# A change to a kernel

A Trainium2 kernel in Tile. Each change is traced through the code before it is run; then its result is given, and at the end why.

## The inputs

From the reference program:

~~~python
D_MODEL = 1024
BATCH = 1
SEQ = 512
DEPTH = 2
A_HEADS = 4
A_HEAD_DIM = 256
A_WIDTH = A_HEADS * A_HEAD_DIM
A_CHUNK = 64
CONV_WIDTH = 4
B_GROUPS = 4
B_GROUP_DIM = 256
B_WIDTH = B_GROUPS * B_GROUP_DIM
POOL_WINDOWS = (2, 4, 8, 16)
C_HEADS = 16
C_HEAD_DIM = 64
C_WIDTH = C_HEADS * C_HEAD_DIM
KV_RANK = 256
IDX_HEADS = 4
IDX_DIM = 64
TOP_K_MAX = 256
Q_BLOCK = 128
NUM_BUCKETS = 32
MAX_DISTANCE = 128
EPS = 1e-6
N_EVEN = (DEPTH + 1) // 2
N_ODD = DEPTH // 2
EVEN_SPLITS = (A_WIDTH, A_WIDTH, A_WIDTH, A_WIDTH, A_WIDTH, 2 * A_HEADS, B_WIDTH, B_WIDTH)
EVEN_IN = sum(EVEN_SPLITS)
ODD_SPLITS = (C_WIDTH, KV_RANK, IDX_HEADS * IDX_DIM, IDX_DIM, IDX_HEADS, C_WIDTH)
ODD_IN = sum(ODD_SPLITS)
kernel_name = 'hybrid_mlstm_pool_dsa_gated'
_drawn_inputs = setup_inputs
def setup_inputs(seed: int = 0) -> dict:
    key = jax.random.key(seed)
    ks = jax.random.split(key, 20)
    nrm = jax.random.normal
    f32 = jnp.float32
    b_i = 0.1 * nrm(ks[4], (N_EVEN, A_HEADS), f32)
    b_f = jnp.linspace(3.0, 6.0, A_HEADS, dtype=f32)[None] + 0.1 * nrm(ks[5], (N_EVEN, A_HEADS), f32)
    return {
        'x': nrm(ks[0], (BATCH, SEQ, D_MODEL), f32),
        'e_norm': 1.0 + 0.02 * nrm(ks[1], (N_EVEN, D_MODEL), f32),
        'e_w_in': nrm(ks[2], (N_EVEN, D_MODEL, EVEN_IN), f32) * D_MODEL ** -0.5,
        'e_conv': nrm(ks[3], (N_EVEN, CONV_WIDTH, 2 * A_WIDTH), f32) * CONV_WIDTH ** -0.5,
        'e_b_if': jnp.concatenate([b_i, b_f], axis=-1),
        'e_g_head': 1.0 + 0.02 * nrm(ks[6], (N_EVEN, A_HEADS, A_HEAD_DIM), f32),
        'e_w_pool': nrm(ks[7], (N_EVEN, B_GROUPS, B_GROUP_DIM, B_GROUP_DIM), f32) * B_GROUP_DIM ** -0.5,
        'e_s_pool': 1.0 + 0.02 * nrm(ks[8], (N_EVEN, B_WIDTH), f32),
        'e_w_out': nrm(ks[9], (N_EVEN, A_WIDTH + B_WIDTH, D_MODEL), f32) * (A_WIDTH + B_WIDTH) ** -0.5,
        'o_norm': 1.0 + 0.02 * nrm(ks[10], (N_ODD, D_MODEL), f32),
        'o_w_in': nrm(ks[11], (N_ODD, D_MODEL, ODD_IN), f32) * D_MODEL ** -0.5,
        'o_g_kv': 1.0 + 0.02 * nrm(ks[12], (N_ODD, KV_RANK), f32),
        'o_w_uk': nrm(ks[13], (N_ODD, KV_RANK, C_WIDTH), f32) * KV_RANK ** -0.5,
        'o_w_uv': nrm(ks[14], (N_ODD, KV_RANK, C_WIDTH), f32) * KV_RANK ** -0.5,
        'o_g_q': 1.0 + 0.02 * nrm(ks[15], (N_ODD, C_HEAD_DIM), f32),
        'o_g_k': 1.0 + 0.02 * nrm(ks[16], (N_ODD, C_HEAD_DIM), f32),
        'o_w_out': nrm(ks[17], (N_ODD, C_WIDTH, D_MODEL), f32) * C_WIDTH ** -0.5,
        'rel_bias': 0.5 * nrm(ks[18], (NUM_BUCKETS, C_HEADS), f32),
    }
def setup_inputs(seed=0):
    import zlib
    import numpy as np
    out = dict(_drawn_inputs(seed))
    spreads = {}
    factors = {'e_norm': 2.727,
     'e_g_head': 5.667,
     'e_s_pool': 6.663,
     'o_norm': 5.295,
     'o_g_kv': 8.0,
     'o_g_q': 8.0,
     'o_g_k': 8.0}
    for name, (base, spread) in spreads.items():
        noise = np.random.default_rng([zlib.crc32(name.encode()), seed]).standard_normal(out[name].shape)
        drawn = base * np.exp(spread * noise) if base else spread * noise
        out[name] = __import__('jax').numpy.asarray(drawn.astype(out[name].dtype))
    for name, factor in factors.items():
        out[name] = (out[name] * factor).astype(out[name].dtype)
    return out
~~~

## The kernel

This version passes the check below.

~~~python
import math
from contextlib import ExitStack
import concourse.bass as bass
import concourse.tile as tile
from concourse import mybir
from concourse._compat import with_exitstack
F32 = mybir.dt.float32
F32R = mybir.dt.float32r
AF = mybir.ActivationFunctionType
ALU = mybir.AluOpType
AX = mybir.AxisListType
S = 512
D = 1024
NT = 4
NK = 8
EPS = 1e-6
BIG = 1e30
MARK = -3e38
O_IDENT, O_TRI, O_SMASK, O_TMASK, O_RC, O_SEL = 0, 128, 256, 384, 896, 912
N_CONST = 912 + 512
def shape_constants():
    import numpy as np
    c = np.zeros((128, N_CONST), np.float32)
    i = np.arange(128)
    c[:, O_IDENT:O_IDENT + 128] = np.eye(128)
    c[:, O_TRI:O_TRI + 128] = i[:, None] <= i[None, :]
    c[:, O_SMASK:O_SMASK + 128] = np.where(i[:, None] <= i[None, :], 0.0, -BIG)
    c[:, O_TMASK + 384:O_TMASK + 512] = np.where(i[:, None] >= i[None, :], 0.0, -BIG)
    c[:, O_RC:O_RC + 16] = 1.0 / np.arange(1, 17)
    for h in range(4):
        c[h, O_SEL + h * 128:O_SEL + (h + 1) * 128] = -1.0
    dist = np.maximum(255 - np.arange(384), 0)
    large = 16 + (np.log(np.maximum(dist, 1) / 16.0) / math.log(8.0) * 16).astype(np.int32)
    bucket = np.where(dist < 16, dist, np.minimum(large, 31))
    onehot = np.zeros((32, 384), np.float32)
    onehot[bucket, np.arange(384)] = 1.0
    return c, onehot
@with_exitstack
def trunk(ctx: ExitStack, tc: tile.TileContext, a: dict, out: bass.AP):
    nc = tc.nc
    V, A, G, T = nc.vector, nc.scalar, nc.gpsimd, nc.tensor
    per = ctx.enter_context(tc.tile_pool(name="per", bufs=1))
    wp = ctx.enter_context(tc.tile_pool(name="wp", bufs=3))
    sm = ctx.enter_context(tc.tile_pool(name="sm", bufs=2))
    PSUM = bass.MemoryType.PSUM
    ps = {}
    ps_pools = ExitStack()
    def psum_pools(**banks):
        ps_pools.close()
        ps.clear()
        for n, b in banks.items():
            ps[n] = ps_pools.enter_context(tc.tile_pool(name="ps_" + n, bufs=b, space=PSUM))
    ctx.callback(ps_pools.close)
    psum_pools(mm=4, bg=4)
    def bank(n):
        return ps[n].tile([128, 512], F32, name=n)
    def mm():
        return bank("mm")
    dr = ctx.enter_context(tc.tile_pool(name="dr", bufs=1, space=bass.MemoryType.DRAM))
    def bg():
        return bank("bg")
    cst = per.tile([128, N_CONST], F32, name="cst")
    nc.sync.dma_start(cst, a["consts"])
    ident = cst[:, O_IDENT:O_IDENT + 128]
    tri = cst[:, O_TRI:O_TRI + 128]
    smask = cst[:, O_SMASK:O_SMASK + 128]
    tmask = cst[:, O_TMASK:O_TMASK + 512]
    rc = cst[:, O_RC:O_RC + 16]
    def bcast_rows(name, n):
        t = per.tile([128, n], F32, name="b_" + name)
        src = a[name]
        G.dma_start(t, bass.AP(tensor=src.tensor, offset=src.offset, ap=[[0, 128], [1, n]]))
        return t
    def load_small(name, shape):
        t = per.tile(shape, F32, name="s_" + name)
        G.dma_start(t, a[name])
        return t
    norm_pool = ExitStack()
    nm = norm_pool.enter_context(tc.tile_pool(name="nm", bufs=1))
    g_bc = nm.tile([128, D], F32, name="g_bc")
    def load_g(name):
        src = a[name]
        nc.sync.dma_start(g_bc, bass.AP(tensor=src.tensor, offset=src.offset, ap=[[0, 128], [1, D]]))
    ones = per.tile([128, 128], F32, name="ones")
    V.memset(ones, 1.0)
    mhalf = per.tile([128, 16], F32, name="mhalf")
    V.memset(mhalf, -0.5)
    def sub_f32r(dst, src, h):
        V.tensor_tensor(dst, src, h.bitcast(F32), op=ALU.subtract)
    def split(h, l, src):
        A.copy(h, src)
        sub_f32r(l, src, h)
    def inv_rms(dst, ss, n):
        V.tensor_scalar(ss, ss, EPS, None, op0=ALU.add)
        G.tensor_tensor(dst, ss, mhalf[:, :n], op=ALU.pow)
    def wtile(shape, loads):
        n = math.prod(shape)
        raw = wp.tile([128, 1024], F32, name="raw")
        wh = wp.tile([128, 1024], F32R, name="wh")
        wl = wp.tile([128, 1024], F32R, name="wl")
        def view(t):
            t = t[:, :n]
            if len(shape) == 2:
                t = t.rearrange("p (x y) -> p x y", x=shape[0])
            return t
        for sl, src in loads:
            nc.sync.dma_start(view(raw)[:, sl[0], sl[1]], src)
        split(wh[:, :n], wl[:, :n], raw[:, :n])
        return view(wh), view(wl)
    ALL = slice(None)
    def wrows(w, r0, nk, c0, n):
        return w[r0:r0 + 128 * nk, c0:c0 + n].rearrange("(k p) c -> p k c", p=128)
    def dense_tok(act, ks, cols, evac, groups=(range(NT),), alloc=None):
        n = sum(x[2] for x in cols)
        step = min(1024 // n, len(ks))
        ws = {}
        for tts in groups:
            acc = {t: alloc(t) if alloc else mm() for t in tts}
            for k0 in range(0, len(ks), step):
                kk = ks[k0:k0 + step]
                if k0 not in ws:
                    loads, off = [], 0
                    for w, c0, m in cols:
                        loads.append(((ALL, slice(off, off + m)), wrows(w, 128 * kk[0], len(kk), c0, m)))
                        off += m
                    ws[k0] = wtile([len(kk), n], loads)
                wh, wl = ws[k0]
                for t in tts:
                    for j, k in enumerate(kk):
                        ah, al = act(k)
                        ts = slice(128 * t, 128 * t + 128)
                        first, last = (k0 + j == 0), (k0 + j == len(ks) - 1)
                        T.matmul(acc[t][:, :n], ah[:, ts], wh[:, j], start=first, stop=False)
                        T.matmul(acc[t][:, :n], ah[:, ts], wl[:, j], start=False, stop=False)
                        T.matmul(acc[t][:, :n], al[:, ts], wh[:, j], start=False, stop=last)
                    if k0 + step >= len(ks):
                        evac(t, acc[t])
    def dense_ch(act, cols, evac):
        loads, off = [], 0
        for w, c0, m in cols:
            loads.append(((ALL, slice(off, off + m)), wrows(w, 0, NK, c0, m)))
            off += m
        wh, wl = wtile([NK, 128], loads)
        ps = mm()
        for k in range(NK):
            ah, al = act(k)
            T.matmul(ps, wh[:, k], ah, start=(k == 0), stop=False)
            T.matmul(ps, wh[:, k], al, start=False, stop=False)
            T.matmul(ps, wl[:, k], ah, start=False, stop=(k == NK - 1))
        evac(ps)
    y_h = per.tile([128, 8, S], F32R, name="y_h")
    y_l = per.tile([128, 8, S], F32R, name="y_l")
    xn_h = per.tile([128, NK, S], F32R, name="xn_h")
    xn_l = per.tile([128, NK, S], F32R, name="xn_l")
    xn = lambda k: (xn_h[:, k], xn_l[:, k])
    def norm_tile(x, t):
        xs = nm.tile([128, D], F32, name="n_xs")
        ss = sm.tile([128, 1], F32, name="n_ss")
        r = sm.tile([128, 1], F32, name="n_r")
        A.activation(xs, x, AF.Square, scale=1.0 / 32, accum_out=ss)
        inv_rms(r, ss, 1)
        V.scalar_tensor_tensor(xs, x, r, g_bc, op0=ALU.mult, op1=ALU.mult)
        ts = slice(128 * t, 128 * t + 128)
        for k0 in (0, 4):
            pt = bg().rearrange("p (a b) -> p a b", a=4)
            for k in range(4):
                T.transpose(pt[:, k], xs[:, 128 * (k0 + k):128 * (k0 + k + 1)], ident)
            split(xn_h[:, k0:k0 + 4, ts], xn_l[:, k0:k0 + 4, ts], pt)
    xv = a["x"].rearrange("b (t p) c -> p (b t) c", p=128)
    load_g("e_norm")
    with tc.tile_pool(name="xt", bufs=4) as xp:
        for t in range(NT):
            xt = xp.tile([128, D], F32, name="xt")
            nc.sync.dma_start(xt, xv[:, t])
            norm_tile(xt, t)
    x_mid = dr.tile([NT, 128, D], F32, name="x_mid")
    x_one = dr.tile([NT, 128, D], F32, name="x_one")
    lines = dr.tile([16, 128, 384], F32, name="lines")
    def bias_lines():
        with tc.tile_pool(name="pr", bufs=1) as pr_:
            rb = pr_.tile([32, 16], F32, name="rb")
            rb31 = pr_.tile([32, 16], F32, name="rb31")
            oneh = pr_.tile([32, 384], F32, name="oneh")
            G.dma_start(rb, a["rel_bias"])
            G.dma_start(oneh, a["onehot"])
            src = a["rel_bias"]
            G.dma_start(rb31, bass.AP(tensor=src.tensor, offset=src.offset + 31 * 16, ap=[[0, 32], [1, 16]]))
            V.tensor_tensor(rb, rb, rb31, op=ALU.subtract)
            p = bg()
            T.matmul(p[0:16, 0:384], rb, oneh, start=True, stop=True)
            lsb = pr_.tile([16, 384], F32, name="lsb")
            A.copy(lsb, p[0:16, 0:384])
            G.dma_start(lines, lsb[:, None, :].to_broadcast([16, 128, 384]))
    w_in, w_out = a["e_w_in"], a["e_w_out"]
    with ExitStack() as l0:
        pv = l0.enter_context(tc.tile_pool(name="pv", bufs=1))
        bif = bcast_rows("e_b_if", 8)
        conv = load_small("conv", [128, 16, 4])
        spool = load_small("spool", [128, 8])
        v_h = pv.tile([128, NT, 2, 258], F32R, name="v_h")
        v_l = pv.tile([128, NT, 2, 258], F32R, name="v_l")
        zb4 = pv.tile([128, NT, 2, 2], F32, name="zb4")
        V.memset(zb4, 0.0)
        V.memset(zb4[:, :, :, 0], 1.0)
        A.copy(v_h[:, :, :, 256:258], zb4)
        V.memset(zb4[:, :, :, 0], 0.0)
        V.tensor_copy(v_l[:, :, :, 256:258], zb4)
        gt = pv.tile([128, NT, 8], F32, name="gt")
        a_tok = pv.tile([128, NT, 4], F32, name="a_tok")
        e_negm = pv.tile([128, NT, 4], F32, name="e_negm")
        m_row = pv.tile([4, S], F32, name="m_row")
        def tok_v(h, with_gates=False):
            e = h % 2
            def ev(t, ps):
                split(v_h[:, t, e, 0:256], v_l[:, t, e, 0:256], ps[:, 0:256])
                if with_gates:
                    V.tensor_tensor(gt[:, t], ps[:, 256:264], bif, op=ALU.add)
            dense_tok(xn, range(NK), [(w_in, 2048 + 256 * h, 256)] + ([(w_in, 5120, 8)] if with_gates else []), ev)
        def gate_chain():
            with tc.tile_pool(name="pg", bufs=1) as pg:
                f = gt[:, :, 4:8]
                nf = pg.tile([128, NT, 4], F32, name="nf")
                lf = pg.tile([128, NT, 4], F32, name="lf")
                V.scalar_tensor_tensor(nf, f, -1.0, f, op0=ALU.mult, op1=ALU.min)
                A.activation(nf, nf, AF.Exp)
                A.activation(nf, nf, AF.Ln, bias=ones[:, 0:1])
                V.scalar_tensor_tensor(lf, f, 0.0, nf, op0=ALU.min, op1=ALU.subtract)
                pb = bg()
                for t in range(NT):
                    o = pb[:, 4 * t:4 * t + 4]
                    for j in range(t + 1):
                        T.matmul(o, tri if j == t else ones, lf[:, j], start=(j == 0), stop=(j == t))
                b = pg.tile([128, NT, 4], F32, name="b_cum")
                V.tensor_copy(b, pb[:, 0:16].rearrange("p (t h) -> p t h", t=NT))
                V.tensor_tensor(a_tok, gt[:, :, 0:4], b, op=ALU.subtract)
                pa = bg()
                for t in range(NT):
                    T.transpose(pa[0:4, 128 * t:128 * t + 128], a_tok[:, t], ident)
                a_row = pg.tile([4, S], F32, name="a_row")
                V.tensor_copy(a_row, pa[0:4, :])
                V.tensor_tensor_scan(m_row, a_row, a_row, 0.0, ALU.max, ALU.max)
                pm = bg()
                for t in range(NT):
                    T.transpose(pm[:, 4 * t:4 * t + 4], m_row[:, 128 * t:128 * t + 128], ident[0:4, 0:4])
                V.tensor_tensor(b, b, pm[:, 0:16].rearrange("p (t h) -> p t h", t=NT), op=ALU.add)
                A.activation(e_negm, b, AF.Exp, scale=-1.0)
        tok_v(0, True)
        tok_v(1)
        gate_chain()
        bias_lines()
        with tc.tile_pool(name="p0b", bufs=2) as pb_:
            ub = [pb_.tile([128, 16 + S], F32, name=f"ub{i}", bufs=1) for i in range(2)]
            for i in range(2):
                V.memset(ub[i][:, 0:16], 0.0)
            for g in range(4):
                win = 2 << g
                pl_h = pb_.tile([128, 2, S], F32R, name="pl_h")
                pl_l = pb_.tile([128, 2, S], F32R, name="pl_l")
                for c in range(2):
                    u = ub[c]
                    def ev_u(ps):
                        A.copy(u[:, 16:], ps)
                        s, d = u, 1
                        while d < win:
                            s2 = pb_.tile([128, 16 + S], F32, name="ws", bufs=3)
                            G.tensor_tensor(s2[:, 2 * d - 1:], s[:, 2 * d - 1:], s[:, d - 1:16 + S - d], op=ALU.add)
                            s, d = s2, 2 * d
                        pl = pb_.tile([128, S], F32, name="pl")
                        V.scalar_tensor_tensor(pl, s[:, 16:], 1.0 / win, u[:, 16:], op0=ALU.mult, op1=ALU.subtract)
                        n = win - 1
                        tmp = pb_.tile([128, 16], F32, name="pfix")
                        G.tensor_tensor(tmp[:, :n], s[:, 16:16 + n], rc[:, :n], op=ALU.mult)
                        G.tensor_tensor(pl[:, :n], tmp[:, :n], u[:, 16:16 + n], op=ALU.subtract)
                        split(pl_h[:, c], pl_l[:, c], pl)
                    dense_ch(xn, [(w_in, 5128 + 256 * g + 128 * c, 128)], ev_u)
                sz = pb_.tile([128, 2, S], F32, name="sz")
                for c in range(2):
                    dense_ch(xn, [(w_in, 6152 + 256 * g + 128 * c, 128)],
                             lambda ps: A.activation(sz[:, c], ps, AF.Silu))
                wh, wl = wtile([2, 256], [((ALL, ALL), a["e_w_pool"][g].rearrange("(k p) c -> p k c", p=128))])
                for c in range(2):
                    p = bg()
                    cs = slice(128 * c, 128 * c + 128)
                    for k in range(2):
                        T.matmul(p, wh[:, k, cs], pl_h[:, k], start=(k == 0), stop=False)
                        T.matmul(p, wh[:, k, cs], pl_l[:, k], start=False, stop=False)
                        T.matmul(p, wl[:, k, cs], pl_h[:, k], start=False, stop=(k == 1))
                    yb = pb_.tile([128, S], F32, name="yb")
                    V.scalar_tensor_tensor(yb, p, spool[:, 2 * g + c:2 * g + c + 1], sz[:, c],
                                           op0=ALU.mult, op1=ALU.mult)
                    split(y_h[:, 2 * g + c], y_l[:, 2 * g + c], yb)
        with ExitStack() as la:
            p0 = la.enter_context(tc.tile_pool(name="p0a", bufs=1))
            t0 = la.enter_context(tc.tile_pool(name="t0a", bufs=2))
            gz, so, qT, kT, W = {}, {}, {}, {}, {}
            def tok_o(pr):
                so[pr] = p0.tile([128, NT, 512], F32, name="so")
                dense_tok(xn, range(NK), [(w_in, 3072 + 512 * pr, 512)],
                          lambda t, ps: A.activation(so[pr][:, t], ps, AF.Sigmoid))
            def tok_z(pr):
                gz[pr] = p0.tile([128, NT, 512], F32, name="gz")
                gh = p0.tile([128, 512], F32, name="gh")
                src = a["e_g_head"]
                G.dma_start(gh, bass.AP(tensor=src.tensor, offset=src.offset + 512 * pr, ap=[[0, 128], [1, 512]]))
                def ev(t, ps):
                    A.activation(gz[pr][:, t], ps, AF.Silu)
                    G.tensor_tensor(gz[pr][:, t], gz[pr][:, t], gh, op=ALU.mult)
                dense_tok(xn, range(NK), [(w_in, 4096 + 512 * pr, 512)], ev)
            def conv_proj(is_k, h):
                th = p0.tile([128, 2, S], F32R, name="k_h" if is_k else "q_h")
                tl = p0.tile([128, 2, S], F32R, name="k_l" if is_k else "q_l")
                for c in range(2):
                    ch = 1024 * is_k + 256 * h + 128 * c
                    def ev(ps):
                        w = conv[:, ch // 128]
                        u = t0.tile([128, S], F32, name="cv", tag="cv")
                        A.activation(u, ps, AF.Copy, scale=w[:, 3:4])
                        for j in (1, 2, 3):
                            V.scalar_tensor_tensor(u[:, j:], ps[:, :S - j], w[:, 3 - j:4 - j], u[:, j:],
                                                   op0=ALU.mult, op1=ALU.add)
                        A.activation(u, u, AF.Silu)
                        split(th[:, c], tl[:, c], u)
                    dense_ch(xn, [(w_in, ch, 128)], ev)
                return th, tl
            def weights(h):
                (qh, ql), (kh, kl) = qT[h], kT[h]
                pn = bg()
                T.matmul(pn, cst[0:4, O_SEL + 128 * h:O_SEL + 128 * h + 128], m_row, start=True, stop=True)
                md = t0.tile([128, NT, 128], F32, name="md", bufs=1)
                V.tensor_tensor(md, pn.rearrange("p (t s) -> p t s", t=NT),
                                smask[:, None, :].to_broadcast([128, NT, 128]), op=ALU.add)
                es = []
                for j in range(NT):
                    n = S - 128 * j
                    e = t0.tile([128, n], F32, name=f"e{j}", bufs=1)
                    es.append(e)
                    bias = a_tok[:, j, h:h + 1]
                    A.activation(e[:, 0:128], md[:, j], AF.Exp, bias=bias)
                    if n > 128:
                        A.activation(e[:, 128:], pn[:, 128 * j + 128:], AF.Exp, bias=bias)
                W[h] = []
                for j in range(NT):
                    n = S - 128 * j
                    m = max(n, 256)
                    lo = S - m
                    p = bg()
                    ks = slice(128 * j, 128 * j + 128)
                    for c in range(2):
                        T.matmul(p[:, lo:], kh[:, c, ks], qh[:, c, lo:], start=(c == 0), stop=False)
                        T.matmul(p[:, lo:], kh[:, c, ks], ql[:, c, lo:], start=False, stop=False)
                        T.matmul(p[:, lo:], kl[:, c, ks], qh[:, c, lo:], start=False, stop=(c == 1))
                    w = es[j]
                    V.scalar_tensor_tensor(w, p[:, S - n:], 1.0 / 16, w, op0=ALU.mult, op1=ALU.mult)
                    wh = t0.tile([128, n], F32R, name=f"w{j}h")
                    wl = t0.tile([128, n], F32R, name=f"w{j}l")
                    split(wh, wl, w)
                    W[h].append((wh, wl))
            def readout(h):
                pr, e = divmod(h, 2)
                cs = slice(256 * e, 256 * e + 256)
                ss = t0.tile([128, NT], F32, name="h_ss")
                for t in range(NT):
                    p = bg()
                    for j in range(t + 1):
                        ts = slice(128 * (t - j), 128 * (t - j) + 128)
                        wh, wl = W[h][j]
                        T.matmul(p[:, 0:258], wh[:, ts], v_h[:, j, e], start=(j == 0), stop=False)
                        T.matmul(p[:, 0:258], wh[:, ts], v_l[:, j, e], start=False, stop=False)
                        T.matmul(p[:, 0:258], wl[:, ts], v_h[:, j, e], start=False, stop=(j == t))
                    den = t0.tile([128, 1], F32, name="den")
                    V.tensor_scalar(den, p[:, 256:257], -1.0, e_negm[:, t, h:h + 1], op0=ALU.mult, op1=ALU.max)
                    V.tensor_scalar(den, p[:, 256:257], den, None, op0=ALU.max)
                    V.reciprocal(den, den)
                    o = so[pr][:, t, cs]
                    V.scalar_tensor_tensor(o, p[:, 0:256], den, o, op0=ALU.mult, op1=ALU.mult)
                    sq = t0.tile([128, 256], F32, name="h_sq", tag="cv")
                    A.activation(sq, o, AF.Square, scale=1.0 / 16, accum_out=ss[:, t:t + 1])
                r = t0.tile([128, NT], F32, name="h_r")
                inv_rms(r, ss, NT)
                for t in range(NT):
                    o = so[pr][:, t, cs]
                    V.scalar_tensor_tensor(o, o, r[:, t:t + 1], gz[pr][:, t, cs], op0=ALU.mult, op1=ALU.mult)
            def e_out_b():
                for hf in range(2):
                    def ev(t, ps):
                        cs = slice(512 * hf, 512 * hf + 512)
                        xr = t0.tile([128, 512], F32, name="xr", tag="cv")
                        nc.sync.dma_start(xr, xv[:, t, cs])
                        V.tensor_tensor(xr, ps, xr, op=ALU.add)
                        nc.sync.dma_start(x_mid[t, :, cs], xr)
                    dense_tok(lambda k: (y_h[:, k - 8], y_l[:, k - 8]), range(8, 16), [(w_out, 512 * hf, 512)], ev)
            ya = {}
            def ya_transpose(pr):
                for c in range(4):
                    p = bg()
                    for t in range(NT):
                        T.transpose(p[:, 128 * t:128 * t + 128], so[pr][:, t, 128 * c:128 * c + 128], ident)
                    split(ya[0][:, 4 * pr + c], ya[1][:, 4 * pr + c], p)
            tok_o(0)
            e_out_b()
            ya[0] = y_h
            ya[1] = y_l
            tok_z(0)
            for h in (0, 1):
                qT[h] = conv_proj(0, h)
                kT[h] = conv_proj(1, h)
                weights(h)
                readout(h)
            ya_transpose(0)
            for h in (2, 3):
                qT[h] = conv_proj(0, h)
                kT[h] = conv_proj(1, h)
                weights(h)
            tok_v(2)
            tok_v(3)
            tok_o(1)
            tok_z(1)
            readout(2)
            readout(3)
            ya_transpose(1)
    load_g("o_norm")
    with tc.tile_pool(name="px", bufs=1) as px:
        x_res = px.tile([128, NT, D], F32, name="x_res")
        for t in range(NT):
            nc.sync.dma_start(x_res[:, t], x_mid[t])
        for hf in range(2):
            def ev(t, ps):
                xs = x_res[:, t, 512 * hf:512 * hf + 512]
                V.tensor_tensor(xs, ps, xs, op=ALU.add)
                if hf == 1:
                    nc.sync.dma_start(x_one[t], x_res[:, t])
                    norm_tile(x_res[:, t], t)
            dense_tok(lambda k: (y_h[:, k], y_l[:, k]), range(8), [(w_out, 512 * hf, 512)], ev)
    norm_pool.close()
    w_in, w_out = a["o_w_in"], a["o_w_out"]
    w_uk, w_uv = a["o_w_uk"], a["o_w_uv"]
    psum_pools(mm=2, bg=1, qk=2, tr=2, po=1)
    both = lambda t: bank(("mm", "qk", "mm", "qk")[t])
    p1 = ctx.enter_context(tc.tile_pool(name="p1", bufs=1))
    t1 = ctx.enter_context(tc.tile_pool(name="t1", bufs=2))
    gkv = bcast_rows("o_g_kv", 256)
    gq8 = load_small("gq", [128, 1])
    gk = load_small("gk", [128, 1])
    V.tensor_scalar(gq8, gq8, 0.125, None, op0=ALU.mult)
    ckv_h = p1.tile([128, 2, S], F32R, name="ckv_h")
    ckv_l = p1.tile([128, 2, S], F32R, name="ckv_l")
    wi = p1.tile([128, NT, 4], F32, name="wi")
    def ev_ckv(t, ps):
        A.activation(wi[:, t], ps[:, 256:260], AF.Copy, scale=1.0 / 16)
        sq = t1.tile([128, 256], F32, name="c_sq", tag="q_sq")
        ss = t1.tile([128, 1], F32, name="c_ss")
        r = t1.tile([128, 1], F32, name="c_r")
        A.activation(sq, ps[:, 0:256], AF.Square, scale=1.0 / 16, accum_out=ss)
        inv_rms(r, ss, 1)
        V.scalar_tensor_tensor(sq, ps[:, 0:256], r, gkv, op0=ALU.mult, op1=ALU.mult)
        p = bg()[:, 0:256].rearrange("p (c t) -> p c t", c=2)
        for c in range(2):
            T.transpose(p[:, c], sq[:, 128 * c:128 * c + 128], ident)
        ts = slice(128 * t, 128 * t + 128)
        split(ckv_h[:, :, ts], ckv_l[:, :, ts], p)
    dense_tok(xn, range(NK), [(w_in, 1024, 256), (w_in, 1600, 4)], ev_ckv, alloc=both)
    qi_h = p1.tile([128, 2, S], F32R, name="qi_h", tag="aq_h", bufs=2)
    qi_l = p1.tile([128, 2, S], F32R, name="qi_l", tag="aq_l", bufs=2)
    ki_h = p1.tile([128, S], F32R, name="ki_h", tag="ak_h", bufs=2)
    ki_l = p1.tile([128, S], F32R, name="ki_l", tag="ak_l", bufs=2)
    dense_ch(xn, [(w_in, 1536, 64), (w_in, 1536, 64)], lambda ps: split(ki_h, ki_l, ps))
    for j in range(2):
        dense_ch(xn, [(w_in, 1280 + 128 * j, 128)], lambda ps: split(qi_h[:, j], qi_l[:, j], ps))
    smk = {0: tmask[:, 384:512]}
    sel = {}
    def scores(i):
        n = 128 * (i + 1)
        qs = slice(128 * i, 128 * i + 128)
        acc = sel[i] = p1.tile([128, n], F32, name=f"sel{i}")
        for h in range(4):
            p = bank("qk")
            e, c = 64 * (h % 2), h // 2
            es = slice(e, e + 64)
            T.matmul(p[:, :n], qi_h[es, c, qs], ki_h[es, :n], start=True, stop=False)
            T.matmul(p[:, :n], qi_h[es, c, qs], ki_l[es, :n], start=False, stop=False)
            T.matmul(p[:, :n], qi_l[es, c, qs], ki_h[es, :n], start=False, stop=True)
            rl = t1.tile([128, 512], F32, name="relu", tag="cb")
            A.activation(rl[:, :n], p[:, :n], AF.Relu)
            V.scalar_tensor_tensor(acc, rl[:, :n], wi[:, i, h:h + 1], tmask[:, 512 - n:] if h == 0 else acc,
                                   op0=ALU.mult, op1=ALU.add)
    def select(i):
        acc = sel[i]
        m8 = t1.tile([128, 8], F32, name="m8")
        for _ in range(16):
            V.max(m8, acc)
            V.match_replace(acc, m8, acc, MARK)
        V.tensor_scalar(acc, acc, MARK, -BIG, op0=ALU.not_equal, op1=ALU.mult)
        smk[i] = acc
    Q = {}
    GR = ((0, 1), (2, 3))
    def head_norm(dst_h, dst_l, gain):
        qn = {}
        def ev(t, ps):
            src = ps[:, 0:256].rearrange("p (h c) -> p h c", h=4)
            sq = t1.tile([128, 4, 64], F32, name="q_sq", tag="q_sq")
            ss = t1.tile([128, 4], F32, name="q_ss")
            r = t1.tile([128, 4], F32, name="q_r")
            A.activation(sq, src, AF.Square, scale=0.125)
            V.tensor_reduce(ss, sq, axis=AX.X, op=ALU.add)
            inv_rms(r, ss, 4)
            qn[t] = q = t1.tile([128, 4, 64], F32, name="q_n", bufs=4)
            V.tensor_tensor(q, src, r[:, :, None].to_broadcast([128, 4, 64]), op=ALU.mult)
            if t % 2 == 0:
                return
            p = bg().rearrange("p (c t) -> p c t", c=2)
            for c in range(2):
                for u in (t - 1, t):
                    T.transpose(p[:, c, 128 * (u - t + 1):128 * (u - t + 2)], qn[u][:, 2 * c:2 * c + 2], ident)
            ts = slice(128 * t - 128, 128 * t + 128)
            A.activation(dst_h[:, :, ts], p, AF.Copy, scale=gain)
            V.scalar_tensor_tensor(dst_l[:, :, ts], p, gain, dst_h[:, :, ts].bitcast(F32),
                                   op0=ALU.mult, op1=ALU.subtract)
        return ev
    def project(c):
        q_h = p1.tile([128, 2, S], F32R, name="aq_h", tag="aq_h", bufs=2)
        q_l = p1.tile([128, 2, S], F32R, name="aq_l", tag="aq_l", bufs=2)
        k_h = p1.tile([128, 2, S], F32R, name="ak_h", tag="ak_h", bufs=2)
        k_l = p1.tile([128, 2, S], F32R, name="ak_l", tag="ak_l", bufs=2)
        v_h = p1.tile([128, NT, 256], F32R, name="av_h", tag="av_h", bufs=2)
        v_l = p1.tile([128, NT, 256], F32R, name="av_l", tag="av_l", bufs=2)
        z = p1.tile([128, 2, S], F32, name="az", tag="az", bufs=2)
        ck = lambda k: (ckv_h[:, k], ckv_l[:, k])
        dense_tok(xn, range(NK), [(w_in, 256 * c, 256)], head_norm(q_h, q_l, gq8), GR)
        dense_tok(ck, range(2), [(w_uk, 256 * c, 256)], head_norm(k_h, k_l, gk), GR)
        dense_tok(ck, range(2), [(w_uv, 256 * c, 256)],
                  lambda t, ps: split(v_h[:, t], v_l[:, t], ps[:, 0:256]), GR)
        for j in range(2):
            dense_ch(xn, [(w_in, 1604 + 256 * c + 128 * j, 128)],
                     lambda ps: A.activation(z[:, j], ps, AF.Silu))
        bias = p1.tile([128, 4, 256], F32, name="abias", tag="abias", bufs=1)
        for e in range(4):
            ap = lines[4 * c + e]
            G.dma_start(bias[:, e], bass.AP(tensor=ap.tensor, offset=ap.offset + 127, ap=[[383, 128], [1, 256]]))
        Q[c] = (q_h, q_l, k_h, k_l, v_h, v_l, z, bias)
    def attend(c, i):
        q_h, q_l, k_h, k_l, v_h, v_l, z, bias = Q[c]
        n = 128 * (i + 1)
        nn = max(n, 256)
        qs = slice(128 * i, 128 * i + 128)
        lo = max(n - 256, 0)
        for pr in range(2):
            probs = []
            for e in range(2):
                hd = 2 * pr + e
                es = slice(64 * e, 64 * e + 64)
                p = bank("qk")
                T.matmul(p[:, :nn], q_h[es, pr, qs], k_h[es, pr, :nn], start=True, stop=False)
                T.matmul(p[:, :nn], q_h[es, pr, qs], k_l[es, pr, :nn], start=False, stop=False)
                T.matmul(p[:, :nn], q_l[es, pr, qs], k_h[es, pr, :nn], start=False, stop=True)
                cb = t1.tile([128, 512], F32, name="cb", tag="cb")
                if lo:
                    G.tensor_copy(cb[:, :lo], smk[i][:, :lo])
                G.tensor_tensor(cb[:, lo:n], smk[i][:, lo:n], bias[:, hd, 256 - (n - lo):], op=ALU.add)
                lg = t1.tile([128, 512], F32, name="lg", tag="lg", bufs=4)
                st = t1.tile([128, 4], F32, name="st", bufs=4)
                V.tensor_tensor_reduce(out=lg[:, :n], in0=p[:, :n], in1=cb[:, :n], scale=-1.0, scalar=3e38,
                                       op0=ALU.add, op1=ALU.min, accum_out=st[:, 0:1])
                A.activation(lg[:, :n], lg[:, :n], AF.Exp, scale=-1.0, bias=st[:, 0:1], accum_out=st[:, 1:2])
                V.reciprocal(st[:, 2:3], st[:, 1:2])
                V.tensor_scalar(lg[:, :n], lg[:, :n], st[:, 2:3], None, op0=ALU.mult)
                probs.append(lg)
            po = bank("po")
            for s0 in range(0, i + 1, 2):
                ss = range(s0, min(s0 + 2, i + 1))
                p = bank("tr")
                for s in ss:
                    for e in range(2):
                        T.transpose(p[:, 256 * (s - s0) + 128 * e:256 * (s - s0) + 128 * e + 128],
                                    probs[e][:, 128 * s:128 * s + 128], ident)
                m = 256 * len(ss)
                pt_h = t1.tile([128, 512], F32R, name="pt_h", bufs=2)
                pt_l = t1.tile([128, 512], F32R, name="pt_l", bufs=2)
                split(pt_h[:, :m], pt_l[:, :m], p[:, :m])
                for s in ss:
                    cs = slice(128 * pr, 128 * pr + 128)
                    ps = slice(256 * (s - s0), 256 * (s - s0) + 256)
                    T.matmul(po[:, :256], v_h[:, s, cs], pt_h[:, ps], start=(s == 0), stop=False)
                    T.matmul(po[:, :256], v_l[:, s, cs], pt_h[:, ps], start=False, stop=False)
                    T.matmul(po[:, :256], v_h[:, s, cs], pt_l[:, ps], start=False, stop=(s == i))
            y = t1.tile([128, 128], F32, name="y")
            for e in range(2):
                es = slice(64 * e, 64 * e + 64)
                V.tensor_tensor(y[es], po[es, 128 * e:128 * e + 128], z[es, pr, qs], op=ALU.mult)
            split(y_h[:, 2 * c + pr, qs], y_l[:, 2 * c + pr, qs], y)
    for i in (1, 2, 3):
        scores(i)
    project(0)
    for i in range(NT):
        if i < 3:
            select(i + 1)
        attend(0, i)
    for c in range(1, 4):
        project(c)
        for i in range(NT):
            attend(c, i)
    ov = out.rearrange("b (t p) c -> p (b t) c", p=128)
    for hf in range(2):
        def ev(t, ps):
            cs = slice(512 * hf, 512 * hf + 512)
            o = t1.tile([128, 512], F32, name="o_sb", tag="lg", bufs=4)
            nc.sync.dma_start(o, x_one[t, :, cs])
            V.tensor_tensor(o, ps, o, op=ALU.add)
            nc.sync.dma_start(ov[:, t, cs], o)
        dense_tok(lambda k: (y_h[:, k], y_l[:, k]), range(8), [(w_out, 512 * hf, 512)], ev, alloc=both)
def layout(inputs):
    import numpy as np
    f = lambda n: np.ascontiguousarray(np.asarray(inputs[n]))
    r = {n: f(n) for n in ("x", "rel_bias")}
    for n in ("e_norm", "e_w_in", "e_b_if", "e_g_head", "e_w_pool", "e_w_out",
              "o_norm", "o_w_in", "o_g_kv", "o_w_uk", "o_w_uv", "o_w_out"):
        r[n] = np.ascontiguousarray(f(n)[0])
    r["conv"] = np.ascontiguousarray(f("e_conv")[0].reshape(4, 16, 128).transpose(2, 1, 0))
    r["spool"] = np.ascontiguousarray(f("e_s_pool")[0].reshape(8, 128).T)
    for n, m in (("gq", "o_g_q"), ("gk", "o_g_k")):
        g = f(m)[0]
        r[n] = np.ascontiguousarray(np.concatenate([g, g])[:, None])
    r["consts"], r["onehot"] = shape_constants()
    return r
def kernel(**inputs):
    import concourse.bacc as _bacc
    from concourse.bass_utils import run_bass_kernel_spmd as _run
    nc = _bacc.Bacc("TRN2", target_bir_lowering=False, num_devices=1)
    host = layout(inputs)
    arrays, aps = {}, {}
    for name, arr in host.items():
        arrays[f"in_{name}_dram"] = arr
        aps[name] = nc.dram_tensor(f"in_{name}_dram", arr.shape, mybir.dt.from_np(arr.dtype),
                                   kind="ExternalInput").ap()
    out = nc.dram_tensor("out_0_dram", (1, S, D), F32, kind="ExternalOutput").ap()
    with tile.TileContext(nc) as tc:
        trunk(tc, aps, out)
    r = _run(nc, [arrays], core_ids=[0])
    return r.results[0]["out_0_dram"]
~~~

## The check

Each version is built for the chip and then run in the instruction-level simulator with its race detector on. The run must end, and the outputs must be finite and agree with the reference within bounds. A version can fail by a data race, a semaphore race, a deadlock, NaN or inf, wrong values, a read of memory that it has not written, or a refusal by the build. The simulator fills memory that was never written with NaN and refuses most reads of bytes that still belong to an earlier tile. Tile gives a tile its slot at its first write; tiles of one tag take their slots in the order in which the code first writes them, while other ready work may be reordered; a deadlock over slots is found when the kernel is built.

## Change 1, to the kernel above

~~~diff
--- before.py
+++ after.py
@@ -16,8 +16,8 @@
 EPS = 1e-6
 BIG = 1e30
 MARK = -3e38
-O_IDENT, O_TRI, O_SMASK, O_TMASK, O_RC, O_SEL = 0, 128, 256, 384, 896, 912
-N_CONST = 912 + 512
+O_IDENT, O_TMASK, O_RC, O_TRI, O_SMASK, O_SEL = 0, 128, 640, 656, 784, 912
+N_CONST, N_KEEP = 912 + 512, 656
 def shape_constants():
     import numpy as np
     c = np.zeros((128, N_CONST), np.float32)
@@ -59,11 +59,9 @@
     dr = ctx.enter_context(tc.tile_pool(name="dr", bufs=1, space=bass.MemoryType.DRAM))
     def bg():
         return bank("bg")
-    cst = per.tile([128, N_CONST], F32, name="cst")
-    nc.sync.dma_start(cst, a["consts"])
+    cst = per.tile([128, N_KEEP], F32, name="cst")
+    nc.sync.dma_start(cst, a["consts"][:, 0:N_KEEP])
     ident = cst[:, O_IDENT:O_IDENT + 128]
-    tri = cst[:, O_TRI:O_TRI + 128]
-    smask = cst[:, O_SMASK:O_SMASK + 128]
     tmask = cst[:, O_TMASK:O_TMASK + 512]
     rc = cst[:, O_RC:O_RC + 16]
     def bcast_rows(name, n):
@@ -194,6 +192,10 @@
     w_in, w_out = a["e_w_in"], a["e_w_out"]
     with ExitStack() as l0:
         pv = l0.enter_context(tc.tile_pool(name="pv", bufs=1))
+        cst0 = pv.tile([128, N_CONST - N_KEEP], F32, name="cst0")
+        nc.sync.dma_start(cst0, a["consts"][:, N_KEEP:])
+        tri = cst0[:, O_TRI - N_KEEP:O_TRI - N_KEEP + 128]
+        smask = cst0[:, O_SMASK - N_KEEP:O_SMASK - N_KEEP + 128]
         bif = bcast_rows("e_b_if", 8)
         conv = load_small("conv", [128, 16, 4])
         spool = load_small("spool", [128, 8])
@@ -325,7 +327,7 @@
             def weights(h):
                 (qh, ql), (kh, kl) = qT[h], kT[h]
                 pn = bg()
-                T.matmul(pn, cst[0:4, O_SEL + 128 * h:O_SEL + 128 * h + 128], m_row, start=True, stop=True)
+                T.matmul(pn, cst0[0:4, O_SEL - N_KEEP + 128 * h:O_SEL - N_KEEP + 128 * h + 128], m_row, start=True, stop=True)
                 md = t0.tile([128, NT, 128], F32, name="md", bufs=1)
                 V.tensor_tensor(md, pn.rearrange("p (t s) -> p t s", t=NT),
                                 smask[:, None, :].to_broadcast([128, NT, 128]), op=ALU.add)
@@ -532,7 +534,7 @@
         for j in range(2):
             dense_ch(xn, [(w_in, 1604 + 256 * c + 128 * j, 128)],
                      lambda ps: A.activation(z[:, j], ps, AF.Silu))
-        bias = p1.tile([128, 4, 256], F32, name="abias", tag="abias", bufs=1)
+        bias = p1.tile([128, 4, 256], F32, name="abias", tag="abias", bufs=2)
         for e in range(4):
             ap = lines[4 * c + e]
             G.dma_start(bias[:, e], bass.AP(tensor=ap.tensor, offset=ap.offset + 127, ap=[[383, 128], [1, 256]]))
@@ -590,11 +592,18 @@
     for i in (1, 2, 3):
         scores(i)
     project(0)
-    for i in range(NT):
-        if i < 3:
-            select(i + 1)
-        attend(0, i)
-    for c in range(1, 4):
+    select(1)
+    attend(0, 0)
+    attend(0, 1)
+    project(1)
+    select(2)
+    attend(0, 2)
+    for i in (0, 1, 2):
+        attend(1, i)
+    select(3)
+    attend(0, 3)
+    attend(1, 3)
+    for c in (2, 3):
         project(c)
         for i in range(NT):
             attend(c, i)
~~~

### Trace

1. The diff, hunk by hunk.
- Constants: column offsets are reordered to `O_IDENT, O_TMASK, O_RC, O_TRI, O_SMASK, O_SEL = 0, 128, 640, 656, 784, 912`; `N_KEEP` is 656.
- `cst` in pool `per` shrinks from 1424 to 656 columns; its DMA takes `[:, 0:N_KEEP]`.
- `cst0`, [128, 768], is new in `pv`, with its own DMA; `tri` and `smask` become views of it.
- The `O_SEL` matmul in `weights` reads `cst0`.
- Tag `abias` goes from one slot to two.
- The attention loop is written out, with `project(1)` before `attend(0, 2)`, and heads 0 and 1 interleaved.

2. Do the offsets tile the array? The ranges are ident 0 to 128, tmask 128 to 640, rc 640 to 656, tri 656 to 784, smask 784 to 912 and sel 912 to 1424. `shape_constants` fills by name, and its widest write ends at 912 + 4·128 = 1424 = `N_CONST`. The tmask block is written at `O_TMASK + 384`, columns 512 to 640, and its earlier columns stay zero. Nothing overlaps, and `cst` ends exactly where rc ends.

3. Does each view read the right part of `cst0`? `tri` starts at 656 − 656 = 0, `smask` at 128, and sel for head h at 256 + 128h. For h = 3 the slice is 640 to 768, the last column being the tile's last. The only writer is `nc.sync.dma_start(cst0, a["consts"][:, N_KEEP:])`, 768 columns into 768, written before `gate_chain` and `weights`. Tile puts the wait between that DMA and the readers.

4. Is any moved constant used after `l0` closes? `tri` is read in `gate_chain`, `smask` and sel in `weights`, all inside `with ExitStack() as l0`. Later code uses `ident` and `tmask`, both kept in `cst`. The matmul operand `cst0[0:4, ...]` is SBUF starting at partition 0, as is `m_row`, both fp32 with a contraction of 4. Legal.

5. Does `project(1)` before `attend(0, 2)` run out of slots? Tag `aq_h` has two: `qi_h`, then Q[0], then Q[1]. Q[1] needs the slot of `qi_h`, whose last readers are the matmuls in `scores(3)`, written before `project(0)`. They wait on nothing later. `ak_*` goes the same way with `ki_*`. `av_*` and `az` take their two slots for Q[0] and Q[1]. `abias` with one slot would make Q[1] wait for `attend(0, 3)`, written after readers of Q[1]; `bufs=2` removes that cycle. `project(2)` reuses Q[0]'s slots after `attend(0, 3)`, and `project(3)` reuses Q[1]'s after `attend(1, 3)`. No cycle.

6. Is each mask ready and each tile (c, i) visited? `select(1)` precedes `attend(0, 1)`; `select(2)` precedes `attend(0, 2)` and `attend(1, 2)`; `select(3)` precedes both i = 3 calls. `smk[0]` is the tmask view. Head group 0 gets i = 0, 1, 2, 3; group 1 gets 0, 1, 2, then 3; groups 2 and 3 run in full. `Q[1]` is set before its first use. Writes to `y_h[:, 2 * c + pr, qs]` are disjoint over (c, pr, i).

7. Do rotating tiles survive the new order? `cb`, `lg`, `st`, `pt_*` and `y` are created and consumed within one `attend`; `q_n` holds two live tiles at a time in four slots. `m8` is local to `select`. PSUM pools total 2+1+2+2+1 = 8 banks, unchanged. No tile of these tags now crosses a call.

8. Space: `abias` adds one tile of 4·256·4 = 4096 bytes per partition, while `cst` gives back 768·4 = 3072. In layer 1 the net growth is 1024 bytes. How near was the limit? Bytes per partition in layer 1, small tiles padded to 32:
- `per`: cst 2624, ones 512, mhalf 64, y and xn 4·16384 = 65536, b_e_b_if 32, conv 256, spool 32, gkv 1024, gq and gk 64. Sum 70144.
- `wp`: 3 names · 3 slots · 4096 = 36864. `sm`: 128.
- `p1`: ckv 8192; `aq_h`, `aq_l`, `ak_h`, `ak_l`, `av_h`, `av_l`, `az` 8192 each, 57344; `abias` 8192; wi 64; sel1 to sel3 1024 + 1536 + 2048 = 4608. Sum 78400.
- `t1`: q_sq 2048, c_ss and c_r 128, cb 4096, m8 64, q_ss and q_r 128, q_n 4096, lg 8192, st 128, pt_h and pt_l 8192, y 1024. Sum 28096.
Total 70144 + 36864 + 128 + 78400 + 28096 = 213632.

9. What is the limit? The Trainium skill's SBUF page gives 224 KiB active less 16 KiB of DMA descriptor scratch, about 208 KiB: 212992 bytes. The new total is 640 over. The old total is 213632 − 1024 = 212608, which fits with 384 to spare, so the sum agrees with the earlier version building.

10. Could padding explain the excess away? Taking small tiles at raw size saves 56 in `per` (gq and gk), 112 in `sm`, and in `t1` 112 for c_ss and c_r, 64 for q_ss and q_r and 64 for st: 408. The total is then 213224, still 232 over.

11. Are all those pools open together? `per`, `wp`, `sm`, `p1` and `t1` are entered on `ctx` and close only with `trunk`. `nm` is closed by `norm_pool.close()` and `px` by its `with` before `p1` opens, and neither is counted. `cst0` died with `l0`. The tags cannot shrink: each is sized to its largest tile, and `ki_h` shares 4096-byte slots with `aq`'s sibling tag `ak_h`.

12. Does layer 0 also matter? There `cst` loses 3072 and `pv` gains 3072, so the peak inside `l0` is unchanged, about 204000 bytes, and fits. Only the layer-1 set is in question.

13. Weighing: the offsets, constants, masks and slot order all close. The one finding is the layer-1 total, where the room released by `cst` does not cover the second `abias` slot. It is met at build, independent of schedule. What remains uncertain is the allocator's exact limit, given only as about 208 KiB, and the overshoot is small. The forecast is a refusal for lack of SBUF space.

Verdict before the run: the build refuses it (chance of passing: 24 in 100).

### Result

The version was refused by the build.

~~~text
ValueError: Not enough space for pool "t1" with 27.4375 kb per partition, max_allocated=0 in MemoryType.SB. There was 26.65625 kb per partition left
  Pool allocated at kernel.py:442
  line 645, in kernel: trunk(tc, aps, out)
~~~

## Trying a fix

Step 8 found it: its 28096 bytes for `t1` are the message's 27.4375 kb. The 26.65625 kb left is 27296, so 800 bytes are missing, not step 9's 640. Sharing tag `q_sq` frees the 1024 of `y` and keeps both `abias` slots.

~~~diff
--- before.py
+++ after.py
@@ -585,5 +585,5 @@
                     T.matmul(po[:, :256], v_l[:, s, cs], pt_h[:, ps], start=False, stop=False)
                     T.matmul(po[:, :256], v_h[:, s, cs], pt_l[:, ps], start=False, stop=(s == i))
-            y = t1.tile([128, 128], F32, name="y")
+            y = t1.tile([128, 128], F32, name="y", tag="q_sq")
             for e in range(2):
                 es = slice(64 * e, 64 * e + 64)
~~~

`y` needs 512 bytes and fits a 1024-byte `q_sq` slot, so `t1` falls to 27072 bytes, 224 below the room left. The new risk is a slot cycle: `head_norm` now waits for `y` of earlier `attend` calls. Each such tile is last read by the `split` or reduction just after it, which needs nothing written later, so no cycle arises. Faults hidden behind the space refusal remain possible, but steps 5 to 7 speak against them. Chance of passing: 90 in 100.

The patched version passed the check.

The run confirms that the whole program now fits and passes, `project(1)` and both `abias` slots kept; the patched version was not run on a chip. The patch cures the fault. It gives up the separate slots of `y`, which now waits on `q_sq` tiles.

"last read by the `split` or reduction": `c_sq` is last read by transposes.

By the sizes in step 8, moving `ones`, `conv`, `spool` and `b_e_b_if` into `pv` would free 832 bytes in layer 1; this was not run.

## Why change 1 failed

The deciding rule is the message's: a pool must fit whole in what remains of the partition. `t1` is the last of the five layer-1 pools to be opened, so it meets the shortage. Before the change, with one `abias` slot, the growth of 1024 bytes was absent and `t1` fitted with 224 to spare.

On a chip. The build refuses this version, so no program exists and nothing reaches a chip.

The trace in hindsight. Steps 8 and 9 decided it: growth of 1024 bytes against a nearly full layer 1.

Step 9, "384 to spare": by the message it should be 224. The 160-byte gap lies in the limit or in the other pools' sizes, and no printed line says which. Step 10's 232 inherits that gap.

Step 11, "The tags cannot shrink", holds for the slot size of each tag; the number of tags could fall, since `y` fits in a `q_sq` slot.

Step 1, "heads 0 and 1 interleaved": the interleaved items are the groups c = 0 and 1, four heads each.

The refusal left the slot order of step 5 untested; the patched version, which keeps the new attention loop, built and passed with it.

To carry over. When a change adds to what its pools need, even if it frees room elsewhere, add up in bytes every pool open together at the fullest point, and compare the sum with the usable bytes of a partition.
